# A change to a kernel

A Trainium2 kernel in Tile. Each change is traced through the code before it is run; then its result is given, and at the end why.

## The inputs

From the reference program:

~~~python
D_MODEL = 1024
BATCH = 1
SEQ = 256
DEPTH = 1
MEM_LEN = 256
POOL_WIDTH = D_MODEL // 2
POOL_WINDOWS = (2, 4, 8, 16)
POOL_GROUP = POOL_WIDTH // len(POOL_WINDOWS)
ATTN_WIDTH = D_MODEL - POOL_WIDTH
ATTN_HEAD_DIM = 64
ATTN_HEADS = ATTN_WIDTH // ATTN_HEAD_DIM
IN_WIDTH = POOL_WIDTH + 3 * ATTN_WIDTH
MOBA_BLOCK = 256
MOBA_TOPK = 3
Q_CHUNK = 16
XATTN_HEADS = 4
XATTN_HEAD_DIM = D_MODEL // XATTN_HEADS
D_FF = -(-8 * D_MODEL // (3 * 256)) * 256
DEEPNORM_ALPHA = (2.0 * DEPTH) ** 0.25
DEEPNORM_BETA = (8.0 * DEPTH) ** -0.25
LN_EPS = 1e-5
kernel_name = "hymba_pool_moba_deepnorm_layer"
_drawn_inputs = setup_inputs
def setup_inputs(seed: int = 0) -> dict:
    key = jax.random.key(seed)
    ks = jax.random.split(key, 20)
    f32 = jnp.float32
    nrm = lambda k, shape, s: jax.random.normal(k, shape, f32) * s
    L, D = DEPTH, D_MODEL
    return {
        "x": nrm(ks[0], (BATCH, SEQ, D), 1.0),
        "mem": nrm(ks[1], (BATCH, MEM_LEN, D), 1.0),
        "w_in": nrm(ks[2], (L, D, IN_WIDTH), D ** -0.5),
        "w_pool": nrm(ks[3], (L, len(POOL_WINDOWS), POOL_GROUP, POOL_GROUP), POOL_GROUP ** -0.5),
        "pool_scale": 1.0 + nrm(ks[4], (L, POOL_WIDTH), 0.02),
        "w_out": nrm(ks[5], (L, D, D), D ** -0.5 * DEEPNORM_BETA),
        "ln1_g": 1.0 + nrm(ks[6], (L, D), 0.02),
        "ln1_b": nrm(ks[7], (L, D), 0.02),
        "w_xq": nrm(ks[8], (L, D, D), D ** -0.5),
        "w_xkv": nrm(ks[9], (L, D, 2 * D), D ** -0.5),
        "w_xo": nrm(ks[10], (L, D, D), D ** -0.5 * DEEPNORM_BETA),
        "ln2_g": 1.0 + nrm(ks[11], (L, D), 0.02),
        "ln2_b": nrm(ks[12], (L, D), 0.02),
        "w_gate": nrm(ks[13], (L, D, D_FF), D ** -0.5),
        "w_up": nrm(ks[14], (L, D, D_FF), D ** -0.5),
        "w_down": nrm(ks[15], (L, D_FF, D), D_FF ** -0.5 * DEEPNORM_BETA),
        "ln3_g": 1.0 + nrm(ks[16], (L, D), 0.02),
        "ln3_b": nrm(ks[17], (L, D), 0.02),
    }
def setup_inputs(seed=0):
    import zlib
    import numpy as np
    out = dict(_drawn_inputs(seed))
    spreads = {}
    factors = {'pool_scale': 8.0,
     'ln1_b': 2.761,
     'ln2_g': 2.728,
     'ln2_b': 2.769,
     'ln3_g': 2.861,
     'ln3_b': 2.874}
    for name, (base, spread) in spreads.items():
        noise = np.random.default_rng([zlib.crc32(name.encode()), seed]).standard_normal(out[name].shape)
        drawn = base * np.exp(spread * noise) if base else spread * noise
        out[name] = __import__('jax').numpy.asarray(drawn.astype(out[name].dtype))
    for name, factor in factors.items():
        out[name] = (out[name] * factor).astype(out[name].dtype)
    return out
~~~

## The kernel

This version passes the check below. Lines that stand in the diff are not repeated here, as marked.

~~~python
from contextlib import ExitStack
import concourse.bass as bass
import concourse.tile as tile
from concourse import mybir
from concourse.masks import make_identity
from concourse._compat import with_exitstack
F32 = mybir.dt.float32
F32R = mybir.dt.float32r
AF = mybir.ActivationFunctionType
OP = mybir.AluOpType
AX = mybir.AxisListType
P = 128
D = 1024
S = 256
# ... lines 15 to 21 stand in the diff
FB = DFF // P
NFC = DFF // CW
WINDOWS = (2, 4, 8, 16)
PADW = 16
# ... lines 26 to 35 stand in the diff
    ln1_g, ln1_b, w_xq, w_xkv, w_xo, ln2_g, ln2_b, w_gate, w_up, w_down, ln3_g, ln3_b, out,
):
    nc = tc.nc
    cp = ctx.enter_context(tc.tile_pool(name="const", bufs=1))
    wp = ctx.enter_context(tc.tile_pool(name="weights", bufs=W_BUFS))
    ap = ctx.enter_context(tc.tile_pool(name="acts", bufs=A8_BUFS))
# ... lines 42 to 56 stand in the diff
    nc.gpsimd.memset(tri, 0.0)
    nc.gpsimd.affine_select(
        out=tri[:, P:], in_=tri[:, P:], compare_op=OP.is_ge, fill=NEG, base=0,
        pattern=[[-1, P]], channel_multiplier=1,
    )
# ... lines 62 to 154 stand in the diff
        pss = [bank(f"ps{j}").rearrange("p (h s) -> p h s", h=2) for j in range(2)]
        for h in range(2):
            for j in range(2):
                hs = slice(j * HD, (j + 1) * HD)
# ... lines 159 to 173 stand in the diff
            q0, q1 = probs[hp // 2, 0, j][:, hp % 2], probs[hp // 2, 1, j][:, hp % 2]
            nc.tensor.transpose(p0[:, j, :P], q0[:, :P], ident)
            nc.tensor.transpose(p0[:, j, P:], q1[:, :P], ident)
            nc.tensor.transpose(p1[:, j, :], q1[:, P:], ident)
        s0 = sp.tile([P, 2, S], F32, name="s0", bufs=2)
# ... lines 179 to 212 stand in the diff
            nxt = sp.tile([P, PADW + S], F32, name="win", bufs=4)
            nc.vector.tensor_add(nxt[:, 2 * n - 1:], cur[:, 2 * n - 1:], cur[:, n - 1:PADW + S - n])
            cur, n = nxt, 2 * n
        nc.vector.tensor_mul(cur[:, PADW:2 * PADW], cur[:, PADW:2 * PADW], fac[:, g, :])
# ... lines 217 to 305 stand in the diff
            for kk in range(2):
# ... lines 307 to 402 stand in the diff
    import numpy as np
    import concourse.bacc as bacc
    from concourse.bass_utils import run_bass_kernel_spmd
    nc = bacc.Bacc("TRN2", target_bir_lowering=False, num_devices=1)
    arrays, args = {}, []
    for name in _INS:
        a = np.ascontiguousarray(inputs[name])
        a = a.reshape(a.shape[1:])
        arrays[f"in_{name}"] = a
        args.append(nc.dram_tensor(f"in_{name}", a.shape, mybir.dt.from_np(a.dtype), kind="ExternalInput").ap())
    args.append(nc.dram_tensor("out_0", (S, D), F32, kind="ExternalOutput").ap())
    with tile.TileContext(nc) as tc:
        decoder_layer(tc, *args)
    r = run_bass_kernel_spmd(nc, [arrays], core_ids=[0])
    return r.results[0]["out_0"].reshape(1, S, D)
~~~

## The check

Each version is built for the chip and then run in the instruction-level simulator with its race detector on. The run must end, and the outputs must be finite and agree with the reference within bounds. A version can fail by a data race, a semaphore race, a deadlock, NaN or inf, wrong values, a read of memory that it has not written, or a refusal by the build. The simulator fills memory that was never written with NaN and refuses most reads of bytes that still belong to an earlier tile. Tile gives a tile its slot at its first write; tiles of one tag take their slots in the order in which the code first writes them, while other ready work may be reordered; a deadlock over slots is found when the kernel is built.

## Change 1, to the kernel above

~~~diff
--- before.py
+++ after.py
@@ -15,7 +15,6 @@
 T = S // P
 KD = D // P
 CW = 256
-HEADS = 8
 HD = 64
 XH = 4
 DFF = 2816
@@ -26,10 +25,47 @@
 ALPHA = 2.0 ** 0.25
 EPS = 1e-5
 NEG = -3.0e38
-RAW_BUFS, W_BUFS = 5, 8
+RAW_BUFS, W_BUFS, AHEAD = 5, 8, 6
 A8_BUFS = 9
-LAST_T = 3
 PR_BUFS = 6
+def r32(t):
+    return t.bitcast(F32)
+class Stream:
+    def __init__(self, nc, pool):
+        self.nc, self.pool = nc, pool
+        self.src, self.tiles, self.notes = [], [], {}
+        self.used = 0
+    def add(self, src, parts=2):
+        n = src.shape[1] // parts
+        first = len(self.src)
+        self.src += [src[:, i * n:(i + 1) * n, :] for i in range(parts)]
+        return range(first, len(self.src))
+    def before(self, number, load):
+        self.notes.setdefault(number, []).append(load)
+    def prepare(self, upto):
+        nc = self.nc
+        while len(self.tiles) < min(upto, len(self.src)):
+            i = len(self.tiles)
+            for load in self.notes.pop(i, []):
+                load()
+            src = self.src[i]
+            raw = self.pool.tile(list(src.shape), F32, tag="raw", name=f"w{i}r", bufs=RAW_BUFS)
+            nc.sync.dma_start(raw, src)
+            hi = self.pool.tile(list(src.shape), F32R, tag="hi", name=f"w{i}h")
+            lo = self.pool.tile(list(src.shape), F32R, tag="lo", name=f"w{i}l")
+            nc.scalar.copy(hi, raw)
+            nc.vector.tensor_sub(lo, raw, r32(hi))
+            self.tiles.append((hi, lo))
+    def get(self, numbers, k):
+        n = self.src[numbers[0]].shape[1]
+        self.prepare(numbers[k // n] + 1)
+        hi, lo = self.tiles[numbers[k // n]]
+        return hi[:, k % n, :], lo[:, k % n, :]
+    def done(self, numbers, k):
+        n = self.src[numbers[0]].shape[1]
+        if k % n == n - 1:
+            self.used += 1
+            self.prepare(self.used + AHEAD)
 @with_exitstack
 def decoder_layer(
     ctx: ExitStack, tc: tile.TileContext, x, mem, w_in, w_pool, pool_scale, w_out,
@@ -42,15 +78,60 @@
     sp = ctx.enter_context(tc.tile_pool(name="small", bufs=3))
     pa = ctx.enter_context(tc.tile_pool(name="pacc", bufs=4, space=bass.MemoryType.PSUM))
     pb = ctx.enter_context(tc.tile_pool(name="pmisc", bufs=4, space=bass.MemoryType.PSUM))
+    ctx.enter_context(tc.manual_schedule())
     def a8(name, dt=F32):
         return ap.tile([P, KD, S], dt, tag="a8", name=name)
     def bank(name):
         return pb.tile([P, 512], F32, tag="b", name=name)
-    def r32(t):
-        return t.bitcast(F32)
+    def accbank(name):
+        return pa.tile([P, 512], F32, tag="acc", name=name)
+    ws = Stream(nc, wp)
+    def cols(w, c0, parts=2):
+        return ws.add(w[:, c0:c0 + CW].rearrange("(k p) n -> p k n", p=P), parts)
+    def rows(w, k0, c0):
+        return ws.add(w[k0 * P:(k0 + 2) * P, c0:c0 + D].rearrange("(k p) n -> p k n", p=P))
+    c_q = [cols(w_in, 512, 4), cols(w_in, 768)]
+    c_k = [cols(w_in, 1024 + c * CW) for c in range(2)]
+    c_v = [cols(w_in, 1536 + c * CW) for c in range(2)]
+    c_u = [cols(w_in, c * CW) for c in range(2)]
+    c_xk = [cols(w_xkv, c * CW) for c in range(4)]
+    c_mix = [rows(w_out, k, 0) for k in range(0, KD, 2)]
+    c_xv = [rows(w_xkv, k, D) for k in range(0, KD, 2)]
+    c_xq = [cols(w_xq, c * CW) for c in range(4)]
+    c_xo = [rows(w_xo, k, 0) for k in range(0, KD, 2)]
+    c_gu = [(cols(w_gate, c * CW), cols(w_up, c * CW)) for c in range(NFC)]
+    c_dn = [rows(w_down, k, 0) for k in range(0, FB, 2)]
     xt = ap.tile([P, T, D], F32, tag="a8", name="xt")
-    for t in range(T):
-        nc.sync.dma_start(xt[:, t, :], x[t * P:(t + 1) * P, :])
+    mt = ap.tile([P, T, D], F32, tag="a8", name="mt")
+    def load_x(c):
+        nc.sync.dma_start(xt[:, :, c * CW:(c + 1) * CW],
+                          x[:, c * CW:(c + 1) * CW].rearrange("(t p) d -> p t d", p=P))
+    def load_mem():
+        nc.sync.dma_start(mt, mem.rearrange("(t p) d -> p t d", p=P))
+    wpl = cp.tile([P, 4, P], F32, name="wpl")
+    psc = cp.tile([P, 4], F32, name="psc")
+    def load_pool():
+        nc.sync.dma_start(wpl, w_pool.rearrange("g c d -> c g d"))
+        with nc.allow_non_contiguous_dma(reason="512 scales"):
+            nc.sync.dma_start(psc, pool_scale.rearrange("(g d) -> d g", g=4))
+    gb = {}
+    def load_gb(i, g, b):
+        def load():
+            gb[i] = []
+            for v, tag in ((g, "g"), (b, "b")):
+                t = cp.tile([P, D], F32, tag=tag, name=f"{tag}{i}")
+                nc.sync.dma_start(t, v[None, :].to_broadcast([P, D]))
+                gb[i].append(t)
+        return load
+    load_x(0)
+    ws.before(c_q[0][1], lambda: load_x(1))
+    ws.before(c_q[0][2], lambda: load_x(2))
+    ws.before(c_q[0][3], lambda: load_x(3))
+    ws.before(c_v[1][0], load_mem)
+    ws.before(c_u[1][0], load_pool)
+    ws.before(c_mix[0][0], load_gb(1, ln1_g, ln1_b))
+    ws.before(c_xo[0][0], load_gb(2, ln2_g, ln2_b))
+    ws.before(c_dn[2][0], load_gb(3, ln3_g, ln3_b))
     ident = cp.tile([P, P], F32, name="ident")
     make_identity(nc, ident)
     tri = cp.tile([P, S], F32, name="tri")
@@ -62,93 +143,105 @@
     cnt = cp.tile([P, PADW], F32, name="cnt")
     nc.gpsimd.iota(cnt, pattern=[[1, PADW]], base=1, channel_multiplier=0,
                    allow_small_or_imprecise_dtypes=True)
-    fac = cp.tile([P, 4, PADW], F32, name="fac")
-    for g, w in enumerate(WINDOWS):
-        nc.vector.tensor_scalar(fac[:, g, :], cnt, float(w), 1.0 / w, op0=OP.min, op1=OP.mult)
-    nc.vector.reciprocal(fac, fac)
     mhalf = cp.tile([P, 1], F32, name="mhalf")
     nc.gpsimd.memset(mhalf, -0.5)
     upad = cp.tile([P, 4, PADW + S], F32, name="upad")
     nc.gpsimd.memset(upad[:, :, :PADW], 0.0)
-    def split(src, shape, name):
-        n = shape[1] // 2
-        his, los = [], []
-        for i in range(2):
-            sh = [shape[0], n, shape[2]]
-            raw = wp.tile(sh, F32, tag="raw", name=name + "_r", bufs=RAW_BUFS)
-            nc.sync.dma_start(raw, src[:, i * n:(i + 1) * n, :])
-            hi = wp.tile(sh, F32R, tag="hi", name=name + "_h")
-            lo = wp.tile(sh, F32R, tag="lo", name=name + "_l")
-            nc.scalar.copy(hi, raw)
-            nc.vector.tensor_sub(lo, raw, r32(hi))
-            his.append(hi)
-            los.append(lo)
-        return his, los
-    def at(parts, k):
-        n = parts[0].shape[1]
-        return parts[k // n][:, k % n, :]
-    def cols(w, c0, name):
-        return split(w[:, c0:c0 + CW].rearrange("(k p) n -> p k n", p=P), [P, KD, CW], name)
-    def rows(w, k0, c0, name):
-        return split(w[k0 * P:(k0 + 2) * P, c0:c0 + D].rearrange("(k p) n -> p k n", p=P),
-                     [P, 2, D], name)
-    def three(ps, wa, wb, xa, xb, start, stop):
-        nc.tensor.matmul(ps, wa, xa, start=start, stop=False)
-        nc.tensor.matmul(ps, wa, xb, start=False, stop=False)
-        nc.tensor.matmul(ps, wb, xa, start=False, stop=stop)
-    def proj_t(ps, w, f, xT):
-        (wh, wl), (xh, xl) = w, xT
-        s = slice(f * P, (f + 1) * P)
+    fac = cp.tile([P, 4, PADW], F32, name="fac")
+    def three(ps, w, y, start, stop):
+        (wa, wb), (ya, yb) = w, y
+        nc.tensor.matmul(ps, wa, ya, start=start, stop=False)
+        nc.tensor.matmul(ps, wa, yb, start=False, stop=False)
+        nc.tensor.matmul(ps, wb, ya, start=False, stop=stop)
+    def pair(hl, *ix):
+        return hl[0][ix], hl[1][ix]
+    ALL = slice(None)
+    def proj_t(pss, numbers, yT, last=True):
+        for f in range(2):
+            for k in range(KD):
+                hi, lo = ws.get(numbers, k)
+                s = slice(f * P, (f + 1) * P)
+                three(pss[f], (hi[:, s], lo[:, s]), pair(yT, ALL, k), k == 0, k == KD - 1)
+                if f == 1 and last:
+                    ws.done(numbers, k)
+                yield
+    def proj_n(ps, numbers, yT, t, last=True):
         for k in range(KD):
-            three(ps, at(wh, k)[:, s], at(wl, k)[:, s], xh[:, k, :], xl[:, k, :], k == 0, k == KD - 1)
-    def proj_n(accs, chunks, xT, ts, first, last):
-        xh, xl = xT
+            three(ps, pair(yT, ALL, k, slice(t * P, (t + 1) * P)), ws.get(numbers, k), k == 0, k == KD - 1)
+            if last:
+                ws.done(numbers, k)
+            yield
+    def proj_rows(acc, chunks, get, ts, ns, first, last, free):
         nk = 2 * len(chunks)
-        for c, (k0, (wh, wl)) in enumerate(chunks):
+        for c, (k0, numbers) in enumerate(chunks):
             for t in ts:
-                tsl = slice(t * P, (t + 1) * P)
                 for j in range(2):
-                    for n in range(2):
-                        ns = slice(n * 512, (n + 1) * 512)
-                        k = k0 + j
-                        i = 2 * c + j
-                        three(accs[t][n], xh[:, k, tsl], xl[:, k, tsl], at(wh, j)[:, ns], at(wl, j)[:, ns],
-                              first and i == 0, last and i == nk - 1)
-    def transposed(dst, tok, t, name):
-        h, l = dst
+                    i = 2 * c + j
+                    y = pair(get(k0 + j), ALL, slice(t * P, (t + 1) * P))
+                    hi, lo = ws.get(numbers, j)
+                    for n in ns:
+                        s = slice(n * 512, (n + 1) * 512)
+                        three(acc[t][n], y, (hi[:, s], lo[:, s]), first and i == 0, last and i == nk - 1)
+                    if free and t == ts[-1]:
+                        ws.done(numbers, j)
+                    yield
+    def run(gen, n=None):
+        while n is None or n > 0:
+            if next(gen, gen) is gen:
+                return False
+            n = None if n is None else n - 1
+        return True
+    def split(h, l, ps, scale=None):
+        nc.scalar.copy(h, ps)
+        nc.vector.tensor_sub(l, ps, r32(h))
+    def transpose_tok(dst, tok, t, k0):
+        ps = bank("tp")
+        for k in range(4):
+            nc.tensor.transpose(ps[:, k * P:(k + 1) * P], tok[:, (k0 + k) * P:(k0 + k + 1) * P], ident)
         ts = slice(t * P, (t + 1) * P)
-        for k0 in range(0, KD, 4):
-            ps = bank(name)
-            for k in range(4):
-                nc.tensor.transpose(ps[:, k * P:(k + 1) * P], tok[:, (k0 + k) * P:(k0 + k + 1) * P], ident)
-            v = ps.rearrange("p (k t) -> p k t", k=4)
-            nc.scalar.copy(h[:, k0:k0 + 4, ts], v)
-            nc.vector.tensor_sub(l[:, k0:k0 + 4, ts], v, r32(h[:, k0:k0 + 4, ts]))
+        split(dst[0][:, k0:k0 + 4, ts], dst[1][:, k0:k0 + 4, ts], ps.rearrange("p (k t) -> p k t", k=4))
     xT = (a8("xTh", F32R), a8("xTl", F32R))
-    for t in range(T):
-        transposed(xT, xt[:, t, :], t, "xtp")
     qkT = a8("qkT")
     qT, kT = qkT[:, 0:4, :], qkT[:, 4:8, :]
-    vt = cp.tile([P, T, 512], F32, name="vt")
-    for dst, c0, sc in ((qT, 512, HD ** -0.5), (kT, 1024, 1.0)):
-        for c in range(2):
-            w = cols(w_in, c0 + c * CW, "wqk")
-            ps = bank("pqk").rearrange("p (f t) -> p f t", f=2)
+    pss = [accbank(f"pq{f}")[:, :S] for f in range(2)]
+    for c in range(4):
+        ws.prepare(c + 1)
+        ps = bank("tx").rearrange("p (k t) -> p k t", k=2)
+        for k in range(2):
+            for t in range(T):
+                nc.tensor.transpose(ps[:, k, t * P:(t + 1) * P],
+                                    xt[:, t, (2 * c + k) * P:(2 * c + k + 1) * P], ident)
+        split(xT[0][:, 2 * c:2 * c + 2, :], xT[1][:, 2 * c:2 * c + 2, :], ps)
+        for k in range(2 * c, 2 * c + 2):
+            hi, lo = ws.get(c_q[0], k)
             for f in range(2):
-                proj_t(ps[:, f, :], w, f, xT)
-            nc.scalar.mul(dst[:, 2 * c:2 * c + 2, :], ps, sc)
-    def softmax(pt, nh, name):
-        mx = sp.tile([P, 4], F32, name="mx")
-        nc.vector.tensor_reduce(mx[:, :nh], pt, op=OP.max, axis=AX.X, negate=True)
-        return mx
-    def exps(dst, src, mx, nh):
-        sm = sp.tile([P, 4], F32, name="sm")
-        for j in range(nh):
+                s = slice(f * P, (f + 1) * P)
+                three(pss[f], (hi[:, s], lo[:, s]), pair(xT, ALL, k), k == 0, k == KD - 1)
+            ws.done(c_q[0], k)
+    for f in range(2):
+        nc.scalar.mul(qT[:, f, :], pss[f], HD ** -0.5)
+    for dst, numbers, sc in ((qT[:, 2:4, :], c_q[1], HD ** -0.5), (kT[:, 0:2, :], c_k[0], 1.0),
+                             (kT[:, 2:4, :], c_k[1], 1.0)):
+        ps = accbank("pqk").rearrange("p (f t) -> p f t", f=2)
+        run(proj_t([ps[:, f, :] for f in range(2)], numbers, xT))
+        nc.scalar.mul(dst, ps, sc)
+    for g, w in enumerate(WINDOWS):
+        nc.vector.tensor_scalar(fac[:, g, :], cnt, float(w), 1.0 / w, op0=OP.min, op1=OP.mult)
+    nc.vector.reciprocal(fac, fac)
+    def exps(dst, src, mx):
+        sm = sp.tile([P, 2], F32, name="sm", bufs=6)
+        for j in range(2):
             nc.scalar.activation(dst[:, j, :], src[:, j, :], AF.Exp, bias=mx[:, j:j + 1], scale=1.0,
                                  accum_out=sm[:, j:j + 1])
-        nc.vector.reciprocal(sm[:, :nh], sm[:, :nh])
-        for j in range(nh):
+        return sm
+    def scaled(dst, sm):
+        nc.vector.reciprocal(sm, sm)
+        for j in range(2):
             nc.vector.tensor_scalar(dst[:, j, :], dst[:, j, :], sm[:, j:j + 1], None, op0=OP.mult)
+    def negmax(src):
+        mx = sp.tile([P, 2], F32, name="mx", bufs=6)
+        nc.vector.tensor_reduce(mx, src, op=OP.max, axis=AX.X, negate=True)
+        return mx
     probs = {}
     def scores(hq, t):
         w = (t + 1) * P
@@ -159,15 +252,18 @@
                 hp = 2 * hq + h
                 nc.tensor.matmul(pss[j][:, h, :w], qT[hs, hp, t * P:(t + 1) * P], kT[hs, hp, :w],
                                  start=True, stop=True)
+        todo = []
         for j in range(2):
-            pr = sp.tile([P, 2, S], F32, name="pr", bufs=PR_BUFS)
-            nc.vector.tensor_add(pr[:, :, :w], pss[j][:, :, :w],
-                                 tri[:, None, S - w:].to_broadcast([P, 2, w]))
-            mx = softmax(pr[:, :, :w], 2, "a")
-            exps(pr[:, :, :w], pr[:, :, :w], mx, 2)
+            pr = sp.tile([P, 2, S], F32, name="pr", bufs=PR_BUFS)[:, :, :w]
+            nc.vector.tensor_add(pr, pss[j][:, :, :w], tri[:, None, S - w:].to_broadcast([P, 2, w]))
+            mx = negmax(pr)
+            todo.append((pr, exps(pr, pr, mx)))
             probs[hq, t, j] = pr
+        for pr, sm in todo:
+            scaled(pr, sm)
     cT = (a8("cTh", F32R), a8("cTl", F32R))
-    def attend(hp):
+    pts = {}
+    def probs_t(hp):
         p0 = bank("pt0").rearrange("p (j t) -> p j t", j=2)
         p1 = bank("pt1")[:, :S].rearrange("p (j t) -> p j t", j=2)
         for j in range(2):
@@ -179,34 +275,19 @@
         s1 = sp.tile([P, 2, P], F32, name="s1", bufs=2)
         nc.vector.tensor_copy(s0, p0)
         nc.scalar.copy(s1, p1)
+        pts[hp] = s0, s1
+    vt = cp.tile([P, T, 512], F32, name="vt")
+    def attend(hp):
+        s0, s1 = pts[hp]
         po = bank("po")
         for j in range(2):
             hs = slice(j * HD, (j + 1) * HD)
             vs = slice((2 * hp + j) * HD, (2 * hp + j + 1) * HD)
             nc.tensor.matmul(po[hs, :S], vt[:, 0, vs], s0[:, j, :], start=True, stop=False)
             nc.tensor.matmul(po[hs, P:S], vt[:, 1, vs], s1[:, j, :], start=False, stop=True)
-        nc.scalar.copy(cT[0][:, 4 + hp, :], po[:, :S])
-        nc.vector.tensor_sub(cT[1][:, 4 + hp, :], po[:, :S], r32(cT[0][:, 4 + hp, :]))
-    for c in range(2):
-        w = cols(w_in, 1536 + c * CW, "wv")
-        ps = bank("pv").rearrange("p (t n) -> p t n", t=2)
-        for t in range(T):
-            ts = slice(t * P, (t + 1) * P)
-            for k in range(KD):
-                three(ps[:, t, :], xT[0][:, k, ts], xT[1][:, k, ts], at(w[0], k), at(w[1], k),
-                      k == 0, k == KD - 1)
-        nc.scalar.copy(vt[:, :, c * CW:(c + 1) * CW], ps)
-    for hq in range(2):
-        for t in range(T):
-            scores(hq, t)
-        for h in range(2):
-            attend(2 * hq + h)
-    wpl = cp.tile([P, 4, P], F32, name="wpl")
-    nc.sync.dma_start(wpl, w_pool.rearrange("g c d -> c g d"))
-    psc = cp.tile([P, 4], F32, name="psc")
-    with nc.allow_non_contiguous_dma(reason="512 scales"):
-        nc.sync.dma_start(psc, pool_scale.rearrange("(g d) -> d g", g=4))
-    def pool_group(g):
+        split(cT[0][:, 4 + hp, :], cT[1][:, 4 + hp, :], po[:, :S])
+    pooled = {}
+    def windows(g):
         w = WINDOWS[g]
         cur, n = upad[:, g, :], 1
         while n < w:
@@ -217,89 +298,139 @@
         pl = sp.tile([P, S], F32, tag="win", name="pl", bufs=4)
         nc.vector.scalar_tensor_tensor(pl, cur[:, PADW:], 1.0 / w, upad[:, g, PADW:],
                                        op0=OP.mult, op1=OP.subtract)
+        pooled[g] = pl
+    def mix_pool(g):
         pm = bank("pm")
-        nc.tensor.matmul(pm[:, :S], wpl[:, g, :], pl, start=True, stop=True)
+        nc.tensor.matmul(pm[:, :S], wpl[:, g, :], pooled[g], start=True, stop=True)
         nc.scalar.activation(cT[0][:, g, :], pm[:, :S], AF.Copy, bias=0.0, scale=psc[:, g:g + 1])
         nc.vector.scalar_tensor_tensor(cT[1][:, g, :], pm[:, :S], psc[:, g:g + 1],
                                        r32(cT[0][:, g, :]), op0=OP.mult, op1=OP.subtract)
-    for c in range(2):
-        w = cols(w_in, c * CW, "wu")
-        ps = bank("pu").rearrange("p (f t) -> p f t", f=2)
-        for f in range(2):
-            proj_t(ps[:, f, :], w, f, xT)
-        nc.scalar.copy(upad[:, 2 * c:2 * c + 2, PADW:], ps)
-        for f in range(2):
-            pool_group(2 * c + f)
-    mt = ap.tile([P, T, D], F32, tag="a8", name="mt")
+    def do_v():
+        for c in range(2):
+            ps = accbank("pv").rearrange("p (t n) -> p t n", t=2)
+            for t in range(T):
+                yield from proj_n(ps[:, t, :], c_v[c], xT, t, t == T - 1)
+            nc.scalar.copy(vt[:, :, c * CW:(c + 1) * CW], ps)
+    def do_u():
+        for c in range(2):
+            ps = accbank("pu").rearrange("p (f t) -> p f t", f=2)
+            yield from proj_t([ps[:, f, :] for f in range(2)], c_u[c], xT)
+            nc.scalar.copy(upad[:, 2 * c:2 * c + 2, PADW:], ps)
+            for f in range(2):
+                windows(2 * c + f)
+    mT = (a8("mTh", F32R), a8("mTl", F32R))
+    xkT = a8("xkT")
+    def do_xk():
+        for c in range(4):
+            ps = accbank("pxk").rearrange("p (f t) -> p f t", f=2)
+            yield from proj_t([ps[:, f, :] for f in range(2)], c_xk[c], mT)
+            nc.scalar.copy(xkT[:, 2 * c:2 * c + 2, :], ps)
+    v, u, xk = do_v(), do_u(), do_xk()
+    scores(0, 0)
+    run(v, 4)
+    scores(0, 1)
+    run(v)
+    scores(1, 0)
+    run(u, 4)
+    scores(1, 1)
+    run(u, 4)
+    probs_t(0)
+    run(u, 4)
+    probs_t(1)
+    run(u, 4)
+    attend(0)
+    run(u, 4)
+    attend(1)
+    run(u)
+    probs_t(2)
     for t in range(T):
-        nc.sync.dma_start(mt[:, t, :], mem[t * P:(t + 1) * P, :])
-    mT = (a8("mTh", F32R), a8("mTl", F32R))
+        transpose_tok(mT, mt[:, t, :], t, 0)
+    probs_t(3)
     for t in range(T):
-        transposed(mT, mt[:, t, :], t, "mtp")
-    xkT = a8("xkT")
-    for c in range(4):
-        w = cols(w_xkv, c * CW, "wxk")
-        ps = bank("pxk").rearrange("p (f t) -> p f t", f=2)
-        for f in range(2):
-            proj_t(ps[:, f, :], w, f, mT)
-        nc.scalar.copy(xkT[:, 2 * c:2 * c + 2, :], ps)
-    def bcast(v, name, tag):
-        t = cp.tile([P, D], F32, tag=tag, name=name)
-        nc.sync.dma_start(t, v[None, :].to_broadcast([P, D]))
-        return t
-    def norm(dst, tok, acc, g, b, after=None):
-        r = sp.tile([P, D], F32, name="r", bufs=2)
-        dst = r if dst is None else dst
-        st = sp.tile([P, 2, 6], F32, name="st")
-        for n in range(2):
+        transpose_tok(mT, mt[:, t, :], t, 4)
+    attend(2)
+    attend(3)
+    mix_pool(0)
+    run(xk, 16)
+    mix_pool(1)
+    run(xk, 16)
+    mix_pool(2)
+    mix_pool(3)
+    run(xk)
+    class Norm:
+        def __init__(self, i, tok, acc, dst=None):
+            self.i, self.tok, self.acc = i, tok, acc
+            self.r = sp.tile([P, D], F32, name="r", bufs=2)
+            self.dst = self.r if dst is None else dst
+            self.st = sp.tile([P, 2, 6], F32, name="st")
+        def add(self, n):
             ns = slice(n * 512, (n + 1) * 512)
-            nc.vector.scalar_tensor_tensor(r[:, ns], tok[:, ns], ALPHA, acc[n], op0=OP.mult, op1=OP.add)
-            nc.vector.bn_stats(st[:, n, :], r[:, ns])
-        mv = sp.tile([P, 2], F32, name="mv")
-        nc.vector.bn_aggr(mv, st)
-        rs = sp.tile([P, 1], F32, name="rs")
-        nc.vector.tensor_scalar(rs, mv[:, 1:2], EPS, None, op0=OP.add)
-        nc.gpsimd.tensor_tensor(rs, rs, mhalf, op=OP.pow)
-        for n in range(2):
+            nc.vector.scalar_tensor_tensor(self.r[:, ns], self.tok[:, ns], ALPHA, self.acc[n],
+                                           op0=OP.mult, op1=OP.add)
+            nc.vector.bn_stats(self.st[:, n, :], self.r[:, ns])
+        def stats(self):
+            self.mv = sp.tile([P, 2], F32, name="mv")
+            nc.vector.bn_aggr(self.mv, self.st)
+            self.rs = sp.tile([P, 1], F32, name="rs")
+            nc.vector.tensor_scalar(self.rs, self.mv[:, 1:2], EPS, None, op0=OP.add)
+            nc.gpsimd.tensor_tensor(self.rs, self.rs, mhalf, op=OP.pow)
+        def scale(self, n):
             ns = slice(n * 512, (n + 1) * 512)
-            nc.vector.scalar_tensor_tensor(r[:, ns], r[:, ns], mv[:, 0:1], g[:, ns],
+            g, b = gb[self.i]
+            nc.vector.scalar_tensor_tensor(self.r[:, ns], self.r[:, ns], self.mv[:, 0:1], g[:, ns],
                                            op0=OP.subtract, op1=OP.mult)
-            nc.vector.scalar_tensor_tensor(dst[:, ns], r[:, ns], rs, b[:, ns],
+            nc.vector.scalar_tensor_tensor(self.dst[:, ns], self.r[:, ns], self.rs, b[:, ns],
                                            op0=OP.mult, op1=OP.add)
-            if after is not None:
-                after(r, ns)
-    def accs(name):
-        return [[pa.tile([P, 512], F32, tag="acc", name=f"{name}{t}{n}") for n in range(2)] for t in range(T)]
-    def natural(w, c0, nk, xT, name, tail):
-        acc = accs(name)
-        chunks = [(k, rows(w, k, c0, "w" + name)) for k in range(0, nk, 2)] if tail is None else None
-        return acc, chunks
-    def project(w, c0, nk, xT, name, tail):
-        acc = accs(name)
-        ks = list(range(0, nk, 2))
-        head, rest = ks[:len(ks) - tail], ks[len(ks) - tail:]
-        for i, k in enumerate(head):
-            proj_n(acc, [(k, rows(w, k, c0, "w" + name))], xT, range(T), i == 0, not rest and i == len(head) - 1)
-        held = [(k, rows(w, k, c0, "w" + name)) for k in rest]
+    def project(chunks, get, held, norms):
+        acc = [[accbank(f"acc{t}{n}") for n in range(2)] for t in range(T)]
+        numbered = [(2 * i, c) for i, c in enumerate(chunks)]
+        head, rest = numbered[:len(chunks) - held], numbered[len(chunks) - held:]
+        if head:
+            yield from proj_rows(acc, head, get, range(T), range(2), True, False, True)
         for t in range(T):
-            if held:
-                proj_n(acc, held, xT, [t], not head, True)
-        return acc
-    g1, b1 = bcast(ln1_g, "g1", "g"), bcast(ln1_b, "b1", "b")
-    acc = project(w_out, 0, KD, cT, "mix", 2)
+            norm = norms(t, acc[t])
+            for n in range(2):
+                yield from proj_rows(acc, rest, get, [t], [n], not head, True, t == T - 1 and n == 1)
+                norm.add(n)
+            norm.stats()
+            yield norm
+    def normed(gen):
+        for got in gen:
+            if got is not None:
+                return got
     h1 = ap.tile([P, T, D], F32, tag="a8", name="h1")
+    mix = project(c_mix, lambda k: (cT[0][:, k], cT[1][:, k]), 2,
+                  lambda t, acc: Norm(1, xt[:, t, :], acc, h1[:, t, :]))
+    n0 = normed(mix)
+    for n in range(2):
+        n0.scale(n)
+    n1 = normed(mix)
+    run(mix)
+    for n in range(2):
+        n1.scale(n)
     h1T = (a8("h1Th", F32R), a8("h1Tl", F32R))
+    xv = ap.tile([P, T, D], F32, tag="a8", name="xv")
+    def do_xv():
+        acc = [[accbank(f"xv{t}{n}") for n in range(2)] for t in range(T)]
+        yield from proj_rows(acc, [(2 * i, c) for i, c in enumerate(c_xv)], lambda k: (mT[0][:, k], mT[1][:, k]),
+                             range(T), range(2), True, True, True)
+        for t in range(T):
+            for n in range(2):
+                nc.scalar.copy(xv[:, t, n * 512:(n + 1) * 512], acc[t][n])
+    gv = do_xv()
+    run(gv, 8)
     for t in range(T):
-        norm(h1[:, t, :], xt[:, t, :], acc[t], g1, b1)
-        transposed(h1T, h1[:, t, :], t, "h1tp")
-    xv = ap.tile([P, T, D], F32, tag="a8", name="xv")
-    acc = project(w_xkv, D, KD, mT, "xv", 0)
-    for t in range(T):
-        for n in range(2):
-            nc.scalar.copy(xv[:, t, n * 512:(n + 1) * 512], acc[t][n])
+        for k0 in (0, 4):
+            transpose_tok(h1T, h1[:, t, :], t, k0)
+            run(gv, 2)
+    run(gv)
     xqT = a8("xqT")
     oT = (a8("oTh", F32R), a8("oTl", F32R))
-    xpr = {}
+    xpr, xpt = {}, {}
+    def do_xq(h):
+        ps = accbank("pxq").rearrange("p (f t) -> p f t", f=2)
+        yield from proj_t([ps[:, f, :] for f in range(2)], c_xq[h], h1T)
+        nc.scalar.mul(xqT[:, 2 * h:2 * h + 2, :], ps, 256 ** -0.5)
     def xscores(h):
         ps = bank("xs").rearrange("p (t s) -> p t s", t=2)
         for t in range(T):
@@ -307,96 +438,102 @@
                 nc.tensor.matmul(ps[:, t, :], xqT[:, 2 * h + kk, t * P:(t + 1) * P], xkT[:, 2 * h + kk, :],
                                  start=kk == 0, stop=kk == 1)
         pr = sp.tile([P, 2, S], F32, name="xpr", tag="pr", bufs=PR_BUFS)
-        mx = softmax(ps, 2, "x")
-        exps(pr, ps, mx, 2)
+        scaled(pr, exps(pr, ps, negmax(ps)))
         xpr[h] = pr
-    def xattend(h):
+    def xprobs_t(h):
         pp = bank("xpt").rearrange("p (s t) -> p s t", s=2)
         for s in range(2):
             for t in range(T):
                 nc.tensor.transpose(pp[:, s, t * P:(t + 1) * P], xpr[h][:, t, s * P:(s + 1) * P], ident)
         st = sp.tile([P, 2, S], F32, name="xst", tag="s0", bufs=2)
         nc.vector.tensor_copy(st, pp)
+        xpt[h] = st
+    def xattend(h):
         po = bank("xo").rearrange("p (d t) -> p d t", d=2)
         for dd in range(2):
             for s in range(2):
                 c = h * 256 + dd * P
-                nc.tensor.matmul(po[:, dd, :], xv[:, s, c:c + P], st[:, s, :], start=s == 0, stop=s == 1)
-        nc.scalar.copy(oT[0][:, 2 * h:2 * h + 2, :], po)
-        nc.vector.tensor_sub(oT[1][:, 2 * h:2 * h + 2, :], po, r32(oT[0][:, 2 * h:2 * h + 2, :]))
-    for h in range(XH):
-        w = cols(w_xq, h * CW, "wxq")
-        ps = bank("pxq").rearrange("p (f t) -> p f t", f=2)
-        for f in range(2):
-            proj_t(ps[:, f, :], w, f, h1T)
-        nc.scalar.mul(xqT[:, 2 * h:2 * h + 2, :], ps, 256 ** -0.5)
-        xscores(h)
-        if h:
-            xattend(h - 1)
-    xattend(XH - 1)
-    g2, b2 = bcast(ln2_g, "g2", "g"), bcast(ln2_b, "b2", "b")
-    acc = project(w_xo, 0, KD, oT, "xo", LAST_T)
+                nc.tensor.matmul(po[:, dd, :], xv[:, s, c:c + P], xpt[h][:, s, :], start=s == 0, stop=s == 1)
+        split(oT[0][:, 2 * h:2 * h + 2, :], oT[1][:, 2 * h:2 * h + 2, :], po)
+    xq = [do_xq(h) for h in range(XH)]
+    run(xq[0])
+    run(xq[1], 4)
+    xscores(0)
+    run(xq[1])
+    run(xq[2], 4)
+    xscores(1)
+    run(xq[2], 6)
+    xprobs_t(0)
+    run(xq[2])
+    run(xq[3], 4)
+    xscores(2)
+    xattend(0)
+    run(xq[3], 6)
+    xprobs_t(1)
+    run(xq[3])
     h2 = ap.tile([P, T, D], F32, tag="a8", name="h2")
+    xo = project(c_xo, lambda k: (oT[0][:, k], oT[1][:, k]), 2,
+                 lambda t, acc: Norm(2, h1[:, t, :], acc, h2[:, t, :]))
+    xattend(1)
+    xprobs_t(2)
+    run(xo, 3)
+    xscores(3)
+    xattend(2)
+    run(xo, 5)
+    xprobs_t(3)
+    xattend(3)
     h2T = (a8("h2Th", F32R), a8("h2Tl", F32R))
-    for t in range(T):
-        norm(h2[:, t, :], h1[:, t, :], acc[t], g2, b2)
-        transposed(h2T, h2[:, t, :], t, "h2tp")
     gT = [(a8(f"gTh{i}", F32R), a8(f"gTl{i}", F32R)) for i in range(3)]
-    def gslot(f):
-        return gT[f // KD][0][:, f % KD], gT[f // KD][1][:, f % KD]
-    wg, wu = cols(w_gate, 0, "wg"), cols(w_up, 0, "wu")
-    for t in range(T):
-        ts = slice(t * P, (t + 1) * P)
-        ps = bank("pgn")
-        for i, w in enumerate((wg, wu)):
-            for k in range(KD):
-                three(ps[:, i * CW:(i + 1) * CW], h2T[0][:, k, ts], h2T[1][:, k, ts], at(w[0], k), at(w[1], k),
-                      k == 0, k == KD - 1)
-        sg = sp.tile([P, 512], F32, tag="pr", name="sg", bufs=PR_BUFS)
-        nc.scalar.activation(sg[:, :CW], ps[:, :CW], AF.Silu, bias=0.0, scale=1.0)
-        nc.vector.tensor_mul(sg[:, :CW], sg[:, :CW], ps[:, CW:])
+    n0 = normed(xo)
+    for n in range(2):
+        n0.scale(n)
+    n1 = normed(xo)
+    run(xo)
+    for k0 in (0, 4):
+        transpose_tok(h2T, h2[:, 0, :], 0, k0)
+    def first_gu(t):
+        ps = accbank("pgn")
+        for i, numbers in enumerate(c_gu[0]):
+            yield from proj_n(ps[:, i * CW:(i + 1) * CW], numbers, h2T, t, t == T - 1)
+        sg = sp.tile([P, 512], F32, tag="pr", name="sg", bufs=PR_BUFS)[:, :CW]
+        nc.scalar.activation(sg, ps[:, :CW], AF.Silu, bias=0.0, scale=1.0)
+        nc.vector.tensor_mul(sg, sg, ps[:, CW:])
+        yield sg
+    def first_gu_t(t, sg):
         pt = bank("pgt")
         for f in range(2):
             nc.tensor.transpose(pt[:, f * P:(f + 1) * P], sg[:, f * P:(f + 1) * P], ident)
-        v = pt[:, :CW].rearrange("p (f t) -> p f t", f=2)
-        nc.scalar.copy(gT[0][0][:, 0:2, ts], v)
-        nc.vector.tensor_sub(gT[0][1][:, 0:2, ts], v, r32(gT[0][0][:, 0:2, ts]))
+        ts = slice(t * P, (t + 1) * P)
+        split(gT[0][0][:, 0:2, ts], gT[0][1][:, 0:2, ts], pt[:, :CW].rearrange("p (f t) -> p f t", f=2))
+    for n in range(2):
+        n1.scale(n)
+    sg0 = normed(first_gu(0))
+    for k0 in (0, 4):
+        transpose_tok(h2T, h2[:, 1, :], 1, k0)
+    gu1 = first_gu(1)
+    run(gu1, 4)
+    first_gu_t(0, sg0)
+    sg1 = normed(gu1)
     for c in range(1, NFC):
-        wg, wu = cols(w_gate, c * CW, "wg"), cols(w_up, c * CW, "wu")
-        pg = bank("pg").rearrange("p (f t) -> p f t", f=2)
+        pg = accbank("pg").rearrange("p (f t) -> p f t", f=2)
         pu = bank("pu").rearrange("p (f t) -> p f t", f=2)
-        for f in range(2):
-            proj_t(pg[:, f, :], wg, f, h2T)
-        for f in range(2):
-            proj_t(pu[:, f, :], wu, f, h2T)
+        run(proj_t([pg[:, f, :] for f in range(2)], c_gu[c][0], h2T))
+        if c == 1:
+            first_gu_t(1, sg1)
+        run(proj_t([pu[:, f, :] for f in range(2)], c_gu[c][1], h2T))
         sg = sp.tile([P, 2, S], F32, name="sgt", tag="pr", bufs=PR_BUFS)
         nc.scalar.activation(sg, pg, AF.Silu, bias=0.0, scale=1.0)
         nc.vector.tensor_mul(sg, sg, pu)
         i, f = divmod(2 * c, KD)
-        nc.scalar.copy(gT[i][0][:, f:f + 2, :], sg)
-        nc.vector.tensor_sub(gT[i][1][:, f:f + 2, :], sg, r32(gT[i][0][:, f:f + 2, :]))
-    g3, b3 = bcast(ln3_g, "g3", "g"), bcast(ln3_b, "b3", "b")
-    acc = accs("dn")
-    ks = list(range(0, FB, 2))
-    def down(chunks, ts, first, last):
-        for c, (k0, (wh, wl)) in enumerate(chunks):
-            for t in ts:
-                tsl = slice(t * P, (t + 1) * P)
-                for j in range(2):
-                    gh, gl = gslot(k0 + j)
-                    for n in range(2):
-                        ns = slice(n * 512, (n + 1) * 512)
-                        i = 2 * c + j
-                        three(acc[t][n], gh[:, tsl], gl[:, tsl], at(wh, j)[:, ns], at(wl, j)[:, ns],
-                              first and i == 0, last and i == 2 * len(chunks) - 1)
-    for k in ks[:-LAST_T]:
-        down([(k, rows(w_down, k, 0, "wd"))], range(T), k == 0, False)
-    held = [(k, rows(w_down, k, 0, "wd")) for k in ks[-LAST_T:]]
+        split(gT[i][0][:, f:f + 2, :], gT[i][1][:, f:f + 2, :], sg)
+    dn = project(c_dn, lambda k: (gT[k // KD][0][:, k % KD], gT[k // KD][1][:, k % KD]), 3,
+                 lambda t, acc: Norm(3, h2[:, t, :], acc))
     for t in range(T):
-        down(held, [t], False, True)
-        def store(r, ns, t=t):
-            nc.sync.dma_start(out[t * P:(t + 1) * P, ns], r[:, ns])
-        norm(None, h2[:, t, :], acc[t], g3, b3, store)
+        norm = normed(dn)
+        for n in range(2):
+            norm.scale(n)
+            nc.sync.dma_start(out[t * P:(t + 1) * P, n * 512:(n + 1) * 512], norm.r[:, n * 512:(n + 1) * 512])
+    run(dn)
 _INS = ["x", "mem", "w_in", "w_pool", "pool_scale", "w_out", "ln1_g", "ln1_b", "w_xq", "w_xkv", "w_xo",
         "ln2_g", "ln2_b", "w_gate", "w_up", "w_down", "ln3_g", "ln3_b"]
 def kernel(**inputs):
~~~

### Trace

1. Hunks, in order.
- Constants: `HEADS` and `LAST_T` go, `AHEAD = 6` comes; `RAW_BUFS`, `W_BUFS`, `A8_BUFS`, `PR_BUFS = 6` keep their values.
- `Stream`: numbered weight tiles on tags raw (5), hi (8), lo (8), loaded ahead by `prepare`.
- `tc.manual_schedule()` is entered; `accbank` gives PSUM tag acc (4) beside tag b (4).
- Loads of x, mem, pool weights and norm vectors become callbacks hung on stream numbers.
- Projections become generators; q, k, v, u, xk move from tag b to tag acc.
- `scores` keeps sliced `pr` tiles; `attend` is cut into `probs_t` and `attend`; mx and sm become [P, 2] with 6 slots.
- The main sequence interleaves `scores`, `probs_t`, `attend` with the v and u projections, and `mix_pool` with the xk projection.
- `Norm`, `project`, cross attention, gate/up, down and the store are rewritten in the same style.

2. Stream numbering. The `add` order is q, k, v, u, xk, mix, xv, xq, xo, gate/up, down, and the consumers run in that order. c_q[0] is 0-3, c_q[1] 4-5, c_k 6-9, c_v 10-13, c_u 14-17. `rows` has shape [P, 2, 1024], so two parts give n = 1, and `done` fires on every j.

3. Do the hi/lo tags run out? `done` calls `self.prepare(self.used + AHEAD)`, so indices used to used+5 are resident: 6 of 8. Held rows take 4 tiles with `held` 2 and 6 with `held` 3, all consumed before `done`, and `get` prepares none beyond used+5 there. For `first_gu` t = 0 the four gate/up tiles stay unfreed, again within 6. Raw dies once hi and lo are made. This closes.

4. Callbacks. Is mt written before its read? Its note is on index 12, prepared when `used` reaches 7, in the k projections; its transposes come after `run(u)`. wpl and psc hang on 16, prepared during v, and `mix_pool` reads them later. `load_x(1)` hangs on index 1 and is issued by `ws.prepare(2)` at the latest, at c = 1, before the transposes of that column block. gb 1 hangs on c_mix[0][0], ahead of `n0.scale`. These close.

5. Tag a8, nine slots. At attend(0): xt, xTh, xTl, mt, cTh, cTl = 6, qkT being dead after scores(1, 1). With mT and then xkT after u: xt, cT two, mT two, and mt or, after it, xkT = 6. Cross attention: h1, xkT, h1T two, xv, xqT, oT two = 8. At the end: h2, h2T two, gT six = 9 exactly, with h1 and oT already dead. It closes for slots taken from a free pool.

6. SBUF in bytes per partition. Weights 20480 + 32768 + 32768 = 86016. Acts 9 x 8192 = 73728. Const: wpl 2048, psc 32, g and b 8192, ident 512, tri 1024, cnt 64, fac 256, mhalf 32, upad 4352, vt 4096 = 20608. Small: pr 12288, win 4352, s0 4096, s1 2048, r 8192, mx and sm 384, st 192, mv 96, rs 96 = 31744. The total is 212096 against about 208 KiB, which the Trainium skill's SBUF page gives as what is usable. It fits by about 700 bytes on 32-byte padding.

7. Tag pr. In `scores`, `for j in range(2)` creates `pr = sp.tile([P, 2, S], F32, name="pr", bufs=PR_BUFS)[:, :, :w]`, first written by `nc.vector.tensor_add(pr, pss[j]...)`. Each call makes 2 tiles. They stay in `probs[hq, t, j]` and are last read by the transposes in `probs_t`.
The code order is: `scores(0, 0)` 2 tiles, `scores(0, 1)` 4, `scores(1, 0)` 6, `run(u, 4)`, `scores(1, 1)` 8, `run(u, 4)`, `probs_t(0)`, `run(u, 4)`, `probs_t(1)`.
Question: does any of the first six die before the seventh is written? `probs_t(hp)` reads `probs[hp // 2, 0, j][:, hp % 2]` and `probs[hp // 2, 1, j]`. So the four hq = 0 tiles need both probs_t(0) and probs_t(1), and the hq = 1 tiles need probs_t(2) and probs_t(3). All four calls stand after `scores(1, 1)`. None is free; six slots are asked to hold seven, then eight. The old loop ran both `attend` calls for one hq before the next hq, so it needed four tiles at a time.

8. Could engines in program order still free a slot? The VectorE add for tile 7 waits for the transposes of probs_t(1). The PSUM page says the VectorE and ScalarE queues are strict FIFO.
- TensorE: scores(1, 1) holds two of four b banks (ps0, ps1), which the stalled adds must read. probs_t(0) takes the other two, pt0 and pt1.
- pt0 is emptied by `nc.vector.tensor_copy(s0, p0)`, behind the stalled add on VectorE. pt1 is emptied by `nc.scalar.copy(s1, p1)`, behind the Exp of scores(1, 1) on ScalarE, which needs tile 7.
- probs_t(1) then finds no b bank for its transposes, so the slot is never released.
The cycle is: tile 7's add → slot → transposes of probs_t(1) → bank → copies of probs_t(0) → tile 7's add.

9. Could the scheduler move the work? `ctx.enter_context(tc.manual_schedule())` is new, and its name and the hand-placed `run(u, 4)` calls say that the written order is kept. A scheduler that reordered freely could hoist the copies past the add, and then six slots would do. That is the only escape. Its body is not printed.

10. Remaining places. mx and sm are consumed inside one or two calls, below 6 slots. win: each group's `pl` stays until `mix_pool`, one per group, and `windows(3)` allocates four `nxt` tiles plus `pl`. With pl 0, 1 and 2 held out of four slots, `windows(3)` has one slot left; its first `nxt` takes it and the second `nxt` reads the first while needing another. `windows(3)` runs inside `run(u)`, before `mix_pool(0)`, so no pl is dead.
This is a second slot cycle, and reordering helps it only if mix_pool(0) can move up, since it depends on pl 0, wpl and psc alone.

11. PSUM acc. Before `project` allocates four acc banks, pxk is copied out. xv's four come after mix's four are read by `Norm.add`. pgn and pg rotate with copies in between. No fault there.

12. Ranking. The pr overflow is met first in code order (8 live against 6), then the win overflow (three held `pl` plus a chain against 4). Both are waits for releases that the code issues later, found when the kernel is built. Space and a8 close. The forecast is a slot deadlock at the build; the doubt is only how much `manual_schedule` may reorder.

Verdict before the run: it deadlocks (chance of passing: 7 in 100).

### Result

The version deadlocked.

~~~text
DeadlockException: Deadlock detected!
Tile w25r_990 (needed by I-991, InstDMACopy from kernel.py::53) is waiting for a slot of tag 'raw' of pool 'weights' (bufs=5); all of that tag's slots are held by w20r_720, w21r_750, w22r_820, w23r_838, w24r_972.
Tile pr_664 (needed by I-665, InstTensorTensor from kernel.py::258) is waiting for a slot of tag 'pr' (without tag= or offset=, a tile's tag is its name) of pool 'small' (bufs=6); all of that tag's slots are held by pr_447, pr_454, pr_486, pr_493, pr_625, pr_632.
Tile pt0_726 (needed by I-728, InstMatmult from kernel.py::271) is waiting for a slot of tag 'b' of pool 'pmisc' (bufs=4); all of that tag's slots are held by ps0_658, ps1_659, pt0_696, pt1_697.
If the tiles on a line above must be live at the same time, raise bufs= for their tag or give some of them another tag.
  line 551, in kernel: with tile.TileContext(nc) as tc:
~~~

## Trying a fix

Steps 7 and 8 hold: `pr_664` wants a seventh slot of six, `pt0_726` finds the four b banks held, and `w25r_990` waits on five stalled raws. A repair must place hq 0's `probs_t` calls before `scores(1, 1)`, and end step 10's `win` overflow; larger `bufs` exceed the about 700 spare bytes.

~~~diff
--- before.py
+++ after.py
@@ -333,13 +333,15 @@
     scores(1, 0)
     run(u, 4)
-    scores(1, 1)
-    run(u, 4)
     probs_t(0)
     run(u, 4)
     probs_t(1)
     run(u, 4)
+    scores(1, 1)
+    run(u, 4)
     attend(0)
     run(u, 4)
     attend(1)
+    mix_pool(0)
+    mix_pool(1)
     run(u)
     probs_t(2)
@@ -351,7 +353,5 @@
     attend(2)
     attend(3)
-    mix_pool(0)
     run(xk, 16)
-    mix_pool(1)
     run(xk, 16)
     mix_pool(2)
~~~

Before `scores(1, 1)`, both hq 0 readers are issued, so four of six `pr` slots can be released. Twenty steps of `u` emit `windows(0)` and `windows(1)`; mixing both then leaves only `pl` 2 held during `windows(3)`, with three slots for its chain. `s0` and `s1` still hold two tiles. Space is unchanged, but its margin of about 700 bytes and the rewritten later sections, which the deadlock has kept from running, remain risks. Chance of passing: 85 in 100.

The patched version passed the check.

The run confirms that the reordered version builds and passes; it was not run on a chip. The `pr` cure keeps six slots: `scores(1, 1)` now follows `probs_t(0)` and `probs_t(1)`. The try's "must" is too strong: one `raw` slot less would free 4096 bytes, which is the size of two more `pr` slots, but no run tried that. The early `mix_pool(0)` and `mix_pool(1)` leave the `xk` interleaving. By count they end the `win` overflow, but no run showed that fault or tested these moves alone.

## Why change 1 failed

The rule comes from the code and the message: a slot is released only after its last reader, and here that reader was written behind the write that needed the slot, in an order that `manual_schedule()` let stand. The reader is on another engine than the stalled write, so that order alone need not deadlock. The banks closed the cycle: `pt0_726` found all four of tag `b` held, two by `scores(1, 1)`, whose adds could not all run, and two by `probs_t(0)`, whose copies stood behind stalled instructions. Before the change the loop finished both `attend` calls of one hq before the next, so the order asked the same six slots for at most four tiles at a time.

On a chip. The build stops while the instructions are being ordered, so no program exists and nothing reaches a chip.

The trace in hindsight. The forecast was right. Steps 7 and 8 decided it; the message names both slot waits of step 8's cycle, and the copies that close it are read from the code.

Step 10 says that mix_pool(0) "depends on pl 0, wpl and psc alone": it also needs a tag `b` bank for `pm` and writes `cT`. Its "only if mix_pool(0) can move up" is too narrow as well, since moving `mix_pool(1)` or `mix_pool(2)` ahead of `windows(3)` would free a slot too.

Step 9 rested on the unprinted body of `manual_schedule`; the result settles that it gave no escape here. Step 10's win overflow was never seen in a run, since the build stopped at the first deadlock.

To carry over. When a change interleaves producers and consumers under a manual schedule, count the tiles of each tag that are live at once before the call that reads the oldest of them for the last time. Where they exceed `bufs`, check whether that reader itself waits, for a slot or PSUM bank, for an operand or in its engine's queue, on anything behind the stalled write.
